# A change to a kernel

A Trainium2 kernel in Tile. Each change is traced through the code before it is run; then its result is given, and at the end why.

## The inputs

From the reference program:

~~~python
D_MODEL = 1024
BATCH = 1
SEQ = 1024
DEPTH = 1
DEC_BATCH = 8
DEC_SEQ = 8
PAST_LEN = 4096
PAGE_SIZE = 128
HEAD_DIM = 64
CONV_WIDTH = 3
A_WIDTH = D_MODEL // 4
B_HEADS = (3 * D_MODEL // 8) // HEAD_DIM
C_Q_HEADS = (3 * D_MODEL // 8) // HEAD_DIM
C_KV_HEADS = C_Q_HEADS // 3
B_WIDTH = B_HEADS * HEAD_DIM
C_WIDTH = C_Q_HEADS * HEAD_DIM
C_KV_WIDTH = C_KV_HEADS * HEAD_DIM
MIX_WIDTH = A_WIDTH + B_WIDTH + C_WIDTH
IN_WIDTH = 3 * A_WIDTH + 3 * B_WIDTH + C_WIDTH + 2 * C_KV_WIDTH
DILATIONS = ((128, 1), (512, 4), (2048, 16))
B_WINDOW_MAX = 2048
C_WINDOW = 128
BLOCK = 128
D_FF = -(-8 * D_MODEL // (3 * 256)) * 256
EPS = 1e-6
ATTN_SCALE = HEAD_DIM ** -0.5
kernel_name = "hybrid_conv_dilated_swa_decoder_step"
_drawn_inputs = setup_inputs
def setup_inputs(seed: int = 0) -> dict:
    key = jax.random.key(seed)
    ks = iter(jax.random.split(key, 32))
    nrm = lambda shape, scale=1.0: jax.random.normal(next(ks), shape, jnp.float32) * scale
    wb = min(B_WINDOW_MAX, PAST_LEN)
    wc = min(C_WINDOW, PAST_LEN)
    return {
        "x_prompt": nrm((BATCH, SEQ, D_MODEL)),
        "x_sample": nrm((DEC_BATCH, DEC_SEQ, D_MODEL)),
        "state_conv": nrm((DEPTH, DEC_BATCH, CONV_WIDTH - 1, A_WIDTH)),
        "cache_b_k": nrm((DEPTH, DEC_BATCH, wb, B_HEADS, HEAD_DIM)),
        "cache_b_v": nrm((DEPTH, DEC_BATCH, wb, B_HEADS, HEAD_DIM)),
        "cache_c_k": nrm((DEPTH, DEC_BATCH, wc, C_KV_HEADS, HEAD_DIM)),
        "cache_c_v": nrm((DEPTH, DEC_BATCH, wc, C_KV_HEADS, HEAD_DIM)),
        "c_prompt": nrm((BATCH, D_MODEL)),
        "c_sample": nrm((DEC_BATCH, D_MODEL)),
        "w_mod": nrm((DEPTH, D_MODEL, 6 * D_MODEL), 0.5 * D_MODEL ** -0.5),
        "b_mod": nrm((DEPTH, 6 * D_MODEL), 0.02),
        "norm_mix": 1.0 + nrm((DEPTH, D_MODEL), 0.02),
        "norm_ffn": 1.0 + nrm((DEPTH, D_MODEL), 0.02),
        "w_in": nrm((DEPTH, D_MODEL, IN_WIDTH), D_MODEL ** -0.5),
        "conv_w": nrm((DEPTH, CONV_WIDTH, A_WIDTH), CONV_WIDTH ** -0.5),
        "sinks": nrm((DEPTH, C_Q_HEADS)),
        "w_out": nrm((DEPTH, MIX_WIDTH, D_MODEL), MIX_WIDTH ** -0.5),
        "w_gate_up": nrm((DEPTH, D_MODEL, 2 * D_FF), D_MODEL ** -0.5),
        "w_down": nrm((DEPTH, D_FF, D_MODEL), D_FF ** -0.5),
        "norm_final": 1.0 + nrm((D_MODEL,), 0.02),
    }
def setup_inputs(seed=0):
    import zlib
    import numpy as np
    out = dict(_drawn_inputs(seed))
    spreads = {}
    factors = {'norm_ffn': 8.0, 'sinks': 8.0, 'norm_final': 2.833}
    for name, (base, spread) in spreads.items():
        noise = np.random.default_rng([zlib.crc32(name.encode()), seed]).standard_normal(out[name].shape)
        drawn = base * np.exp(spread * noise) if base else spread * noise
        out[name] = __import__('jax').numpy.asarray(drawn.astype(out[name].dtype))
    for name, factor in factors.items():
        out[name] = (out[name] * factor).astype(out[name].dtype)
    return out
~~~

## The kernel

This version passes the check below. Parts that the changes do not touch are left out, as marked.

~~~python
# ... lines 1 to 3 stand in the diff
from concourse import mybir
F32 = mybir.dt.float32
F32R = mybir.dt.float32r
AF = mybir.ActivationFunctionType
OP = mybir.AluOpType
PSUM = bass.MemoryType.PSUM
D = 1024
KC = 8
SEQ = 1024
NS = 64
T = SEQ + NS
# ... lines 15 to 28 stand in the diff
            st(name="act", bufs=1) as actp, st(name="stream", bufs=1) as stream, \
            st(name="psum", bufs=1, space=PSUM) as psum:
        _build(nc, tc, d, cst, rows, actp, stream, psum)
# ... lines 32 to 37 stand in the diff
    def row(name):
# ... lines 39 to 55 stand in the diff
                dst, src = state["copies"].pop(0)
                S.dma_start(dst, src)
    for p in range(3):
        for q in range(4):
            sl = slice(32 * q, 32 * q + 32)
            state["copies"].append((d["bk_a"][p, sl], d["bk1"][p, sl]))
            state["copies"].append((d["bk_b"][p, sl], d["bk0"][p, sl, :, 8:]))
    for b in range(DB):
        state["copies"].append((d["bv_a"][b], d["bv1"][b]))
# ... lines 65 to 92 stand in the diff
    csil = cst.tile([128, KC, 9], F32, name="csil")
    S.activation(csil, cT, AF.Silu)
    csp = cst.tile([128, KC, 18], F32R, name="csp")
    S.activation(csp[:, :, 0:9], csil, AF.Copy)
    V.tensor_tensor(csp[:, :, 9:18], csil, csp[:, :, 0:9].bitcast(F32), op=OP.subtract)
    smp = {}
    for n in ("kc", "vc", "qc0", "qc1", "qc2", "k0", "q0", "v0", "k1", "q1", "v1", "k2", "q2", "v2"):
        smp[n] = cst.tile([128, NS], F32, name="smp_" + n)
    mixs = [cst.tile([128, NS], F32, name=f"mixs{i}") for i in range(8)]
    def bc(ap):
        return ap.to_broadcast([128, DB, DS])
    def bi(ap):
        return ap.rearrange("p (b i) -> p b i", b=DB)
    def modb(blk):
# ... lines 107 to 127 stand in the diff
            if s in (1, 4):
                gcol = gT[:, (0 if s == 1 else 8) + k:(0 if s == 1 else 8) + k + 1]
                V.tensor_scalar(MOD[:, blk, :], ps2[:, j * 16:j * 16 + 9], biasT[:, blk:blk + 1], gcol,
                                op0=OP.add, op1=OP.mult)
            else:
                V.tensor_scalar(MOD[:, blk, :], ps2[:, j * 16:j * 16 + 9], biasT[:, blk:blk + 1], None,
                                op0=OP.add)
    def mm3(ps, sp, kcs, a, n, koff=0, first=True, last=True, acol=None):
        m = len(kcs)
        for j, (wk, ak) in enumerate(kcs):
            w_hi, w_lo = sp(0, wk), sp(1, wk)
            PE.matmul(ps[:, :n], lhsT=w_hi, rhs=a(0, ak), start=first and j == 0, stop=False)
            PE.matmul(ps[:, :n], lhsT=w_hi, rhs=a(1, ak), start=False, stop=False)
            PE.matmul(ps[:, :n], lhsT=w_lo, rhs=a(0, ak), start=False, stop=last and j == m - 1)
    def wsel(sp):
        w = sp.rearrange("p h (k c) -> p h k c", c=128)
        return lambda h, k: w[:, h, k, :]
    def asel(acts, g):
# ... lines 146 to 201 stand in the diff
            ins = evac(ps, g)
        return ins
# ... lines 204 to 210 stand in the diff
            evac_plain(gps[b][g], g, r, smp[name])
    mix = [None] * 8
    with tc.tile_pool(name="attn", bufs=1) as at:
        maskB = at.tile([128, SEQ], F32, name="maskB")
        SP.dma_start(maskB, d["maskB"])
        maskC = at.tile([128, 256], F32, name="maskC")
        SP.dma_start(maskC, d["maskC"])
        def kv_stacks(kn, vn):
            kr, vr = prow[kn], prow[vn]
            KH = []
            KL = at.tile([128, SEQ], F32R, tag="KL", bufs=1, name="KL")
            for hd in range(2):
                kh = at.tile([128, SEQ], F32R, tag="KH", bufs=2, name="KH")
# ... lines 224 to 230 stand in the diff
            for q in range(2):
                ps = ps_tile("t")
                for k in range(4):
                    PE.transpose(ps[:, k * 128:(k + 1) * 128], vr[:, (q * 4 + k) * 128:(q * 4 + k + 1) * 128],
                                 ident)
                pv = ps.rearrange("p (k h d) -> p k h d", k=4, h=2)
                S.activation(Vt[:, q * 4:q * 4 + 4, :, 0, :], pv, AF.Copy)
# ... lines 238 to 240 left out
        def attend(qn, stacks, mixrow, sinks=None):
            qr = prow[qn]
            KH, KL, Vt = stacks
            windowed = sinks is not None
            for hd in range(2):
                o = 64 * hd
                for j in range(4):
# ... lines 248 to 254 stand in the diff
                        i = 2 * j + qi
                        k0 = max(0, i - 1) if windowed else 0
                        nk = (i + 1 - k0) * 128
                        Sb = at.tile([128, 1024], F32, tag="S", bufs=3, name="Sb")
                        st = at.tile([128, 8], F32, tag="st", bufs=4, name="st")
                        if nk <= 512:
                            segs = [(0, nk)]
# ... lines 262 to 265 left out
                        moff = (256 - nk) if windowed else (7 - i) * 128
                        mk = maskC if windowed else maskB
                        for si, (s0, sn) in enumerate(segs):
                            ps = ps_tile("s")
                            kk = slice(k0 * 128 + s0, k0 * 128 + s0 + sn)
                            qsl = slice(qi * 128, qi * 128 + 128)
                            PE.matmul(ps[:, :sn], lhsT=QS[:, qsl], rhs=KH[hd][:, kk], start=True, stop=False)
# ... lines 273 to 291 stand in the diff
                        P.append((Sb, k0))
                    po = ps_tile("o")
                    if windowed:
                        todo = [(2 * j, (0, 1)), (2 * j + 1, (1,))]
                        if j:
# ... lines 297 to 302 left out
                    for ch in chunks:
                        pt = ps_tile("t")
                        col, lay = 0, []
                        for kb, qis in ch:
                            lay.append((kb, col, qis))
                            for qi in qis:
                                Sb, k0 = P[qi]
# ... lines 310 to 314 left out
                        for kb, c0, qis in lay:
                            w = 128 * len(qis)
                            q0 = 128 * qis[0]
                            for hl in range(2):
                                PE.matmul(po[:, q0:q0 + w], lhsT=Vt[:, kb, hd].rearrange("p a b -> p (a b)"),
                                          rhs=PT[:, hl, c0:c0 + w], start=(nmm == 0),
                                          stop=(nmm == 2 * len(todo) - 1))
                                nmm += 1
# ... lines 323 to 336 stand in the diff
            for x, nm in enumerate(("k", "q", "v")):
                proj_plain(5 + 3 * p + x, f"{nm}{p}")
            SP.dma_start(d["bk_p"][p], prow[f"k{p}"][:, :SEQ])
            SP.dma_start(d["bv_p"][p], prow[f"v{p}"][:, :SEQ])
            SP.dma_start(d["bk_n"][p], smp[f"k{p}"])
            SP.dma_start(d["bv_n"][p], smp[f"v{p}"])
# ... lines 343 to 345 left out
        for a in range(2):
# ... lines 347 to 367 left out
            def ev_g(ps, g):
                c0, n = GRP[g]
                m = min(n, SEQ - c0)
                ins = V.tensor_tensor(cv[:, c0:c0 + m], cv[:, c0:c0 + m], ps[:, :m], op=OP.mult)
                if g == 2:
                    ins = V.tensor_tensor(mixs[a], cv[:, SEQ:], ps[:, m:n], op=OP.mult)
# ... lines 374 to 377 left out
    for g, (c0, n) in enumerate(GRP):
# ... lines 379 to 388 left out
    with tc.tile_pool(name="samp", bufs=1) as sm:
# ... lines 390 to 394 left out
        qd = QD.rearrange("p (b x) -> p b x", x=16)
        def spread_q(s):
            for hd in range(2):
                o = 64 * hd
                src = bi(smp[s][o:o + 64, :])
# ... lines 400 to 407 stand in the diff
            ps = ps_tile("t")
            for x, nme in enumerate(names):
                PE.transpose(ps[:NS, x * 128:(x + 1) * 128], smp[nme], ident)
            vn = sm.tile([NS, w], F32, name="vn_" + names[0])
            S.activation(vn, ps[:NS, :w], AF.Copy)
            return vn
        maskCS = sm.tile([128, 192], F32, name="maskCS")
# ... lines 415 to 422 left out
        for j in range(3):
            spread_q(f"qc{j}")
            ps = ps_tile("s")
            for b in range(DB):
                PE.matmul(ps[:, :128], lhsT=QZ[:, b * 128:(b + 1) * 128], rhs=kcc[:, b, :],
                          start=(b == 0), stop=(b == DB - 1))
            PE.matmul(ps[:, 128:192], lhsT=QD, rhs=smp["kc"], start=True, stop=True)
# ... lines 430 to 436 stand in the diff
            PE.transpose(pt[:, :128], Sb[:, :128], ident)
            PE.transpose(pt[:NS, 128:256], Sb[:, 128:192], ident)
            S.activation(PTc[:, :, j * 16:j * 16 + 16], pt[:, :128].rearrange("p (b x) -> p b x", b=DB), AF.Copy)
            S.activation(PTcn[:, :, j * 16:j * 16 + 16], pt[:NS, 128:256].rearrange("p (b x) -> p b x", b=DB),
                         AF.Copy)
        for b in range(DB):
            po = ps_tile("s")
# ... lines 444 to 447 left out
            if b == 0:
                pc = ps_tile("t")
# ... lines 450 to 459 left out
        for p in range(3):
            spread_q(f"q{p}")
            Sb = sm.tile([128, 1344], F32, tag="Ss", bufs=1, name="Ss")
            st = sm.tile([128, 8], F32, tag="st", bufs=4, name="st")
            for t in range(6):
                ps = ps_tile("s")
                if t < 5:
                    n = 256
                    for bh in range(2):
                        kt = sm.tile([128, 4, 256], F32, tag="kv", bufs=3, name="kt")
                        src = d["bk0"][p, :, bh * 4:bh * 4 + 4, t * 256:(t + 1) * 256] if t < 4 else \
                            d["bk1"][p, :, bh * 4:bh * 4 + 4, 768:1024]
                        SP.dma_start(kt, src)
                        for b4 in range(4):
                            b = bh * 4 + b4
                            PE.matmul(ps[:, :256], lhsT=QZ[:, b * 128:(b + 1) * 128], rhs=kt[:, b4, :],
                                      start=(b == 0), stop=(b == DB - 1))
                else:
# ... lines 478 to 485 stand in the diff
                nb = 4 if q < 2 else 2
                for x in range(nb):
                    kt = q * 4 + x
                    PE.transpose(pt[:, x * 128:(x + 1) * 128], Sb[:, kt * 128:(kt + 1) * 128], ident)
                ptv = pt.rearrange("p (k b x) -> p k b x", k=4, b=DB)
                for x in range(nb):
                    (S.activation(PT[:, q * 4 + x, :, p * 16:p * 16 + 16], ptv[:, x], AF.Copy) if x % 2 == 0
# ... lines 493 to 496 left out
        for b in range(DB):
            po = ps_tile("s")
            for q in range(5):
                vt = sm.tile([128, 2, 384], F32, tag="kv", bufs=3, name="vt")
                if q < 4:
                    src = d["bv0"][b, q * 256:(q + 1) * 256, :]
                else:
                    src = d["bv1"][b, 768:1024, :]
# ... lines 505 to 511 left out
            pb = ps_tile("t")
            for p in range(3):
                PE.transpose(pb[:, p * 48:(p + 1) * 48], ob[:, p * 128:(p + 1) * 128], ident[:48, :48])
            for p in range(3):
                for hd in range(2):
                    o = 64 * hd
# ... lines 518 to 524 stand in the diff
        S.activation(mx[2][:, 0, k, m2:n], mixs[k], AF.Copy)
        V.tensor_tensor(mx[2][:, 1, k, m2:n], mixs[k], mx[2][:, 0, k, m2:n].bitcast(F32), op=OP.subtract)
    with tc.tile_pool(name="ffn", bufs=1) as ff:
        def tmp():
            return ff.tile([128, 364], F32, tag="tmp", bufs=4, name="tmp")
        def add_gated(m, g, ps, gate):
            c0, n = GRP[g]
            k = min(n, SEQ - c0)
            ins = V.scalar_tensor_tensor(x1[m][:, c0:c0 + k], ps[:, :k], MOD[:, gate + m, 0:1],
                                         x1[m][:, c0:c0 + k], op0=OP.mult, op1=OP.add)
            if g == 2:
                t = ff.tile([128, NS], F32, tag="ts", bufs=2, name="ts")
                V.tensor_tensor(bi(t), bi(ps[:, k:n]), modb(gate + m), op=OP.mult)
                ins = V.tensor_tensor(x1[m][:, SEQ:], x1[m][:, SEQ:], t, op=OP.add)
# ... lines 539 to 555 stand in the diff
            c0, n = GRP[g]
            m = min(n, SEQ - c0)
            r = rstd(g)
            h2[g] = act_tile()
            for k in range(KC):
                t = tmp()
# ... lines 562 to 564 left out
                if g == 2:
                    V.tensor_tensor(bi(t[:, m:n]), bi(t[:, m:n]), modb(32 + k), op=OP.mult)
                    V.tensor_tensor(bi(t[:, m:n]), bi(t[:, m:n]), modb(24 + k), op=OP.add)
                S.activation(h2[g][:, 0, k, :n], t[:, :n], AF.Copy)
                G.tensor_tensor(h2[g][:, 1, k, :n], t[:, :n], h2[g][:, 0, k, :n].bitcast(F32),
                                op=OP.subtract)
# ... lines 571 to 577 stand in the diff
                    add_gated(m, g, ps, 16)
            for g in gs:
                second_norm(g)
        for f0, nf in FF_GROUPS:
            last = f0 + nf == NFF
# ... lines 583 to 596 stand in the diff
                    mm3(ps, wsel(w), ALLK, asel(h2, g), n)
                    V.tensor_tensor(u[:, c0:c0 + n], u[:, c0:c0 + n], ps[:, :n], op=OP.mult)
                    S.activation(hh[:, 0, c0:c0 + n], u[:, c0:c0 + n], AF.Copy)
                    V.tensor_tensor(hh[:, 1, c0:c0 + n], u[:, c0:c0 + n], hh[:, 0, c0:c0 + n].bitcast(F32),
                                    op=OP.subtract)
                hid.append(hh)
            def down(w, mo, m, g):
                c0, n = GRP[g]
                ps = ps_tile("g")
                wv = w.rearrange("p h (m k c) -> p h m k c", k=nf, c=128)
                mm3(ps, lambda hl, k: wv[:, hl, mo, k, :], [(k, k) for k in range(nf)],
                    lambda hl, k: hid[k][:, hl, c0:c0 + n], n)
# ... lines 609 to 620 stand in the diff
                    r = rstd(g)
                    for k in range(KC):
                        V.scalar_tensor_tensor(x1[k][:, c0:c0 + n], x1[k][:, c0:c0 + n], gT[:, 16 + k:17 + k],
                                               r[:, :n], op0=OP.mult, op1=OP.mult)
                        (SP if k % 2 else S).dma_start(d["yT"][k][:, c0:c0 + n], x1[k][:, c0:c0 + n])
def _w_blocks(w, cols):
    return np.stack([w[:, c].reshape(8, 128, 128).transpose(1, 0, 2).reshape(128, 1024) for c in cols])
def _c_head_cols(base):
    return [np.concatenate([base + 64 * j + np.arange(64), base + 64 * (3 + j) + np.arange(64)]) for j in range(3)]
def _tables():
    q = np.arange(128)[:, None]
    c = np.arange(1024)[None, :]
# ... lines 633 to 643 stand in the diff
    pos = np.concatenate([16 * (half0 // 8) + half0 % 8, 16 * (96 + np.arange(256) // 8) + 8 + np.arange(256) % 8])
    dist = 2048 + ri[:, None] - pos[None, :]
    cnt = ((dist <= 128).astype(int) + ((dist <= 512) & (dist % 4 == 0)) + ((dist <= 2048) & (dist % 16 == 0)))
    nb, nj = np.arange(64) // 8, np.arange(64) % 8
    dn = ri[:, None] - nj[None, :]
    ok = (rb[:, None] == nb[None, :]) & (dn >= 0)
# ... lines 650 to 656 stand in the diff
                ident=np.eye(128, dtype=np.float32))
def _chunks(v, n):
    return v.reshape(n, 128).T
def _mod_blocks():
    return [(k, 8 + k) for k in range(8)] + [(16 + 2 * k, 17 + 2 * k) for k in range(4)] + \
        [(24 + k, 32 + k) for k in range(8)] + [(40 + 2 * k, 41 + 2 * k) for k in range(4)]
def kernel(**inputs):
# ... lines 664 to 667 left out
    w_in = a["w_in"][0]
    ar = np.arange(128)
    cols = [2304 + ar, 2432 + ar] + _c_head_cols(1920)
# ... lines 671 to 675 left out
    w_out = a["w_out"][0][perm]
    gu, dn = a["w_gate_up"][0], a["w_down"][0]
    wm = a["w_mod"][0].reshape(2, 4, 128, 48, 128)
    wmod = np.stack([wm[:, :, :, list(t), :].transpose(0, 2, 1, 3, 4).reshape(2, 128, 1024) for t in _mod_blocks()])
# ... lines 680 to 685 left out
    arrays = dict(
        xT=np.concatenate([a["x_prompt"][0].T, a["x_sample"].reshape(64, 1024).T], axis=1).reshape(8, 128, T),
        cT=np.concatenate([a["c_prompt"], a["c_sample"]], axis=0).T.reshape(8, 128, 9).transpose(1, 0, 2),
        bT=_chunks(a["b_mod"][0], 48),
        gT=np.concatenate([_chunks(a[n].reshape(-1), 8) for n in ("norm_mix", "norm_ffn", "norm_final")], axis=1),
        convw=a["conv_w"][0].reshape(3, 2, 128).transpose(2, 1, 0),
        convs=a["state_conv"][0].reshape(8, 2, 2, 128).transpose(2, 3, 0, 1),
        sinkB=np.broadcast_to(sk[None, :], (128, 6)),
        sinkS=np.stack([sk[np.array([j, 3 + j])][(np.arange(128) // 8) % 2] for j in range(3)], axis=1),
        wmod=wmod,
        w_in=_w_blocks(w_in, cols),
        w_out=_w_blocks(w_out, [128 * m + ar for m in range(8)]),
        w_gu=np.stack([_w_blocks(gu, [128 * f + ar, DFF + 128 * f + ar]) for f in range(NFF)]),
        w_dn=dn[:2560].reshape(5, 4, 128, 4, 2, 128).transpose(0, 3, 2, 4, 1, 5).reshape(5, 4, 128, 1024),
        w_dl=dn[2560:].reshape(2, 128, 2, 4, 128).transpose(2, 1, 3, 0, 4).reshape(2, 128, 1024),
# ... lines 701 to 709 left out
                cck_o=(8, 120, 128), ccv_o=(8, 120, 128))
    nc = bacc.Bacc("TRN2", target_bir_lowering=False, num_devices=1)
    d = {}
    for k, v in arrays.items():
# ... lines 714 to 720 stand in the diff
    y = o["yT"].reshape(1024, T).T
    y_p, y_s = y[:SEQ].reshape(1, 1024, 1024), y[SEQ:].reshape(8, 8, 1024)
    conv_p = o["conv_p"].reshape(256, 2).T.reshape(1, 1, 2, 256)
    conv_s = o["conv_s"].reshape(256, 8, 2).transpose(1, 2, 0).reshape(1, 8, 2, 256)
    def prompt(t, hds):
        return t.reshape(hds * 64, -1).T.reshape(1, 1, -1, hds, 64)
# ... lines 727 to 730 left out
        return np.stack([av, bvv], axis=2).reshape(1, 8, 2048, 6, 64)
# ... lines 732 to 738 left out
    return tuple(np.ascontiguousarray(t) for t in res)
~~~

## The check

Each version is built for the chip and then run in the instruction-level simulator with its race detector on. The run must end, and the outputs must be finite and agree with the reference within bounds. A version can fail by a data race, a semaphore race, a deadlock, NaN or inf, wrong values, a read of memory that it has not written, or a refusal by the build. The simulator fills memory that was never written with NaN and refuses most reads of bytes that still belong to an earlier tile. Tile gives a tile its slot at its first write; tiles of one tag take their slots in the order in which the code first writes them, while other ready work may be reordered; a deadlock over slots is found when the kernel is built. The race detector takes semaphore waits and drains, with what follows from them, as order. Queue order serves between TensorE's matmuls and transposes, except in the row-tile case below; on another engine it does not order a compute instruction's write after an earlier compute instruction's read, whatever the distance. It also counts as data races, when nothing orders them, two engines on one PSUM bank and 32-partition quadrant, reads included; two matmuls from different row tiles of one tiling mode into one bank and quadrant; and two Pool instructions in which different Q7 cores both read or both write the same 16 partitions, the cores being counted from each operand's start partition. A wait on an engine's compute instruction covers its earlier compute instructions. Most reads of SBUF or PSUM bytes last written under another tensor's name are refused, padding included.

## Change 1, to the kernel above

~~~diff
--- before.py
+++ after.py
@@ -1,3 +1,4 @@
+from contextlib import ExitStack
 import numpy as np
 import concourse.bass as bass
 import concourse.tile as tile
@@ -15,14 +16,15 @@
 DB = 8
 DS = 8
 WB = 2048
+NWHOLE = 4
+LEAD = 3
+MODX = (0, 2, 4)
 DFF = 2816
 NFF = DFF // 128
 EPS = 1e-6
-NEG = -1.0e30
+BIG = 1.0e30
 GRP = ((0, 364), (364, 362), (726, 362))
 FF_GROUPS = ((0, 4), (4, 4), (8, 4), (12, 4), (16, 4), (20, 2))
-class Ctx:
-    pass
 def build(nc, tc, d):
     st = tc.tile_pool
     with st(name="const", bufs=1) as cst, st(name="rows", bufs=1) as rows, \
@@ -32,6 +34,8 @@
 def _build(nc, tc, d, cst, rows, actp, stream, psum):
     V, S, G, PE, SP = nc.vector, nc.scalar, nc.gpsimd, nc.tensor, nc.sync
     state = {"n": 0, "copies": []}
+    start = ExitStack()
+    stp = start.enter_context(tc.tile_pool(name="start", bufs=1))
     def ps_tile(tag):
         bufs = {"g": 3, "s": 2, "t": 2, "o": 1}[tag]
         return psum.tile([128, 512], F32, tag=tag, bufs=bufs, name="ps_" + tag)
@@ -39,17 +43,16 @@
         return rows.tile([128, T], F32, tag="row", bufs=10, name=name)
     def act_tile():
         return actp.tile([128, 2, KC, 364], F32R, tag="act", bufs=3, name="act")
-    def split(src, cols, pool=None, tag="w", rb=3, sb=2, sub=None):
-        pool = pool or stream
-        raw = pool.tile([128, 1024], F32, tag=tag + "raw", bufs=rb, name=tag + "raw")
+    def halves(raw, cols, pool, tag, bufs, sub):
+        sp = pool.tile([128, 2, 1024], F32R, tag=tag, bufs=bufs, name=tag)
+        S.activation(sp[:, 0, :cols], raw[:, :cols], AF.Copy)
+        sub.tensor_tensor(sp[:, 1, :cols], raw[:, :cols], sp[:, 0, :cols].bitcast(F32), op=OP.subtract)
+        return sp
+    def split(src, cols=1024, sub=None):
+        raw = stream.tile([128, 1024], F32, tag="wraw", bufs=3, name="wraw")
         SP.dma_start(raw[:, :cols], src)
-        sp = pool.tile([128, 2, 1024], F32R, tag=tag + "sp", bufs=sb, name=tag + "sp")
-        S.activation(sp[:, 0, :cols], raw[:, :cols], AF.Copy)
         state["n"] += 1
-        eng = sub or (G if state["n"] % 2 else V)
-        eng.tensor_tensor(sp[:, 1, :cols], raw[:, :cols], sp[:, 0, :cols].bitcast(F32),
-                          op=OP.subtract)
-        return sp
+        return halves(raw, cols, stream, "wsp", 2, sub or (G if state["n"] % 2 else V))
     def next_copy(after):
         if state["copies"]:
             with tc.issue_after(after.ins):
@@ -65,28 +68,38 @@
         state["copies"].append((d["bv_b"][b], d["bv0"][b, 8:]))
     state["copies"].append((d["cck_o"], d["cckn"][:, 8:]))
     state["copies"].append((d["ccv_o"], d["ccvn"][:, 8:]))
+    cT = cst.tile([128, KC, 9], F32, name="cT")
+    S.dma_start(cT, d["cT"])
+    xr = [row(f"x{k}") for k in range(KC)]
+    mraw = {}
+    def mod_load(t, pool, bufs, tag="mraw"):
+        mraw[t] = []
+        for half in range(2):
+            r = pool.tile([128, 1024], F32, tag=tag, bufs=bufs, name=tag)
+            SP.dma_start(r, d["wmod"][t, half])
+            mraw[t].append(r)
+    for k in range(KC):
+        if k in MODX:
+            mod_load(MODX.index(k), stp, 6)
+        SP.dma_start(xr[k], d["xT"][k])
     ident = cst.tile([128, 128], F32, name="ident")
     SP.dma_start(ident, d["ident"])
     sel = cst.tile([18, 9], F32, name="sel")
     SP.dma_start(sel, d["sel"])
-    cT = cst.tile([128, KC, 9], F32, name="cT")
-    SP.dma_start(cT, d["cT"])
     biasT = cst.tile([128, 48], F32, name="biasT")
-    SP.dma_start(biasT, d["bT"])
+    G.dma_start(biasT, d["bT"])
     gT = cst.tile([128, 24], F32, name="gT")
-    SP.dma_start(gT, d["gT"])
+    G.dma_start(gT, d["gT"])
     convw = cst.tile([128, 2, 3], F32, name="convw")
-    SP.dma_start(convw, d["convw"])
+    G.dma_start(convw, d["convw"])
     sinkB = cst.tile([128, 6], F32, name="sinkB")
-    SP.dma_start(sinkB, d["sinkB"])
+    G.dma_start(sinkB, d["sinkB"])
     sinkS = cst.tile([128, 3], F32, name="sinkS")
-    SP.dma_start(sinkS, d["sinkS"])
-    ones = cst.tile([128, 128], F32, name="ones")
+    G.dma_start(sinkS, d["sinkS"])
+    ones = cst.tile([128, 1], F32, name="ones")
     V.memset(ones, 1.0)
-    epst = cst.tile([128, 1], F32, name="epst")
-    V.memset(epst, EPS)
-    V.tensor_scalar(sinkB, sinkB, 8.0, None, op0=OP.mult)
-    V.tensor_scalar(sinkS, sinkS, 8.0, None, op0=OP.mult)
+    V.tensor_scalar(sinkB, sinkB, -1.0, None, op0=OP.mult)
+    V.tensor_scalar(sinkS, sinkS, -1.0, None, op0=OP.mult)
     for s in (1, 4):
         V.tensor_scalar(biasT[:, s * 8:s * 8 + 8], biasT[:, s * 8:s * 8 + 8], 1.0, None, op0=OP.add)
     MOD = cst.tile([128, 48, 9], F32, name="MOD")
@@ -107,21 +120,26 @@
         return MOD[:, blk, 1:9][:, :, None].to_broadcast([128, DB, DS])
     MOD_TILES = [(k, 8 + k) for k in range(8)] + [(16 + 2 * k, 17 + 2 * k) for k in range(4)] + \
                 [(24 + k, 32 + k) for k in range(8)] + [(40 + 2 * k, 41 + 2 * k) for k in range(4)]
-    def mod_tile(t, pool, rb, sb, tag="m"):
+    def mod_tile(t, pool, sb, whole, sub, tag="msp"):
         ps = ps_tile("o")
-        for half in range(2):
-            sp = split(d["wmod"][t, half], 1024, pool=pool, tag=tag, rb=rb, sb=sb, sub=V)
-            w = sp.rearrange("p h (k c) -> p h k c", k=4)
+        for half, raw in enumerate(mraw.pop(t)):
+            if not whole:
+                sp = halves(raw, 1024, pool, tag, sb, sub).rearrange("p h (k c) -> p h k c", k=4)
             for k in range(4):
                 kc = half * 4 + k
+                if whole:
+                    PE.matmul(ps[:9, :256], lhsT=csil[:, kc, :], rhs=raw[:, k * 256:(k + 1) * 256],
+                              start=(kc == 0), stop=(kc == 7))
+                    continue
                 for h in range(2):
-                    PE.matmul(ps[:18, :256], lhsT=csp[:, kc, :], rhs=w[:, h, k, :],
+                    PE.matmul(ps[:18, :256], lhsT=csp[:, kc, :], rhs=sp[:, h, k, :],
                               start=(kc == 0 and h == 0), stop=(kc == 7 and h == 1))
+        m = 9 if whole else 18
         ev = cst.tile([18, 256], F32, tag="modev", bufs=2, name="modev")
-        S.activation(ev, ps[:18, :256], AF.Copy)
+        S.activation(ev[:m], ps[:m, :256], AF.Copy)
         ps2 = ps_tile("t")
         for j in range(2):
-            PE.matmul(ps2[:, j * 16:j * 16 + 9], lhsT=ev[:, j * 128:(j + 1) * 128], rhs=sel,
+            PE.matmul(ps2[:, j * 16:j * 16 + 9], lhsT=ev[:m, j * 128:(j + 1) * 128], rhs=sel[:m],
                       start=True, stop=True)
         for j, blk in enumerate(MOD_TILES[t]):
             s, k = divmod(blk, 8)
@@ -146,56 +164,74 @@
         n = GRP[g][1]
         return lambda h, k: acts[g][:, h, k, :n]
     ALLK = [(k, k) for k in range(KC)]
+    def inv_rms(pool, sums, n):
+        v = pool.tile([128, n], F32, tag="ir_v", bufs=2, name="ir_v")
+        y = pool.tile([128, n], F32, tag="ir_y", bufs=2, name="ir_y")
+        t = pool.tile([128, n], F32, tag="ir_t", bufs=2, name="ir_t")
+        V.tensor_scalar(v, sums, 1.0 / D, EPS, op0=OP.mult, op1=OP.add)
+        S.activation(y, v, AF.Sqrt)
+        V.reciprocal(y, y)
+        V.tensor_mul(t, y, y)
+        V.tensor_mul(t, t, v)
+        V.tensor_scalar(t, t, -0.5, 1.5, op0=OP.mult, op1=OP.add)
+        V.tensor_mul(y, y, t)
+        return y
     h = [act_tile() for _ in range(3)]
-    with tc.tile_pool(name="start", bufs=1) as stp:
-        xr = []
-        for k in range(KC):
-            r = row(f"x{k}")
-            (SP if k % 2 == 0 else S).dma_start(r, d["xT"][k])
-            xr.append(r)
-        acc, sq = row("acc"), row("sq")
-        S.activation(acc, xr[0], AF.Square)
-        for k in range(1, KC):
-            S.activation(sq, xr[k], AF.Square)
-            V.tensor_add(acc, acc, sq)
+    w0 = split(d["w_in"][0])
+    w1 = split(d["w_in"][1])
+    acc = stp.tile([128, 1152], F32, name="acc0")
+    G.memset(acc[:, T:], 1.0)
+    S.activation(acc[:, :T], xr[0], AF.Square)
+    for k in range(1, KC):
+        sq = row("sq")
+        S.activation(sq, xr[k], AF.Square)
+        V.tensor_add(acc[:, :T], acc[:, :T], sq)
+    for k in range(LEAD):
+        if k not in mraw:
+            mod_load(k, stp, 6)
+        mod_tile(k, stp, 3, k < NWHOLE, G if k % 2 else V)
+    pss = ps_tile("g")
+    for t in range(9):
+        PE.matmul(pss[:, t:t + 1], lhsT=acc[:, t * 128:(t + 1) * 128], rhs=ones, start=True, stop=True)
+    rr = inv_rms(stp, pss[:, :9], 9)
+    rrow = row("rrow")
+    for g in range(3):
+        ps = ps_tile("g")
+        for t in range(3):
+            PE.matmul(ps[:, t * 128:(t + 1) * 128], lhsT=rr[:, 3 * g + t:3 * g + t + 1].to_broadcast([128, 128]),
+                      rhs=ident, start=True, stop=True)
+        n = min(384, T - 384 * g)
+        S.activation(rrow[:, 384 * g:384 * g + n], ps[:, :n], AF.Copy)
+    gps = [[ps_tile("g") for _ in range(3)], [ps_tile("s"), ps_tile("s"), ps_tile("t")]]
+    for k in range(KC):
+        if k + LEAD < KC:
+            t = k + LEAD
+            mod_load(t, stp, 6)
+            mod_tile(t, stp, 3, t < NWHOLE, G if t % 2 else V)
+        r = xr[k]
+        (V if k % 2 == 0 else G).tensor_mul(r, r, rrow)
+        V.tensor_scalar(r[:, :SEQ], r[:, :SEQ], MOD[:, 8 + k, 0:1], MOD[:, k, 0:1],
+                        op0=OP.mult, op1=OP.add)
+        V.tensor_tensor(bi(r[:, SEQ:]), bi(r[:, SEQ:]), modb(8 + k), op=OP.mult)
+        V.tensor_tensor(bi(r[:, SEQ:]), bi(r[:, SEQ:]), modb(k), op=OP.add)
         for g, (c0, n) in enumerate(GRP):
-            ps = ps_tile("g")
-            PE.matmul(ps[:, :n], lhsT=ones, rhs=acc[:, c0:c0 + n], start=True, stop=True)
-            S.activation(sq[:, c0:c0 + n], ps[:, :n], AF.Sqrt, scale=1.0 / D, bias=epst[:, 0:1])
-            V.reciprocal(sq[:, c0:c0 + n], sq[:, c0:c0 + n])
-        for k in range(KC):
-            (V if k % 2 else G).tensor_mul(xr[k], xr[k], sq)
-        w0 = split(d["w_in"][0], 1024)
-        w1 = split(d["w_in"][1], 1024)
-        gps = [[ps_tile("g") for _ in range(3)], [ps_tile("s"), ps_tile("s"), ps_tile("t")]]
-        for k in range(KC):
-            mod_tile(k, stp, 4, 3)
-            r = xr[k]
-            V.tensor_scalar(r[:, :SEQ], r[:, :SEQ], MOD[:, 8 + k, 0:1], MOD[:, k, 0:1],
-                            op0=OP.mult, op1=OP.add)
-            V.tensor_tensor(bi(r[:, SEQ:]), bi(r[:, SEQ:]), modb(8 + k), op=OP.mult)
-            V.tensor_tensor(bi(r[:, SEQ:]), bi(r[:, SEQ:]), modb(k), op=OP.add)
-            for g, (c0, n) in enumerate(GRP):
-                S.activation(h[g][:, 0, k, :n], r[:, c0:c0 + n], AF.Copy)
-                (V if k % 2 else G).tensor_tensor(h[g][:, 1, k, :n], r[:, c0:c0 + n],
-                                h[g][:, 0, k, :n].bitcast(F32), op=OP.subtract)
-            for b, w in enumerate((w0, w1)):
-                for g in range(3):
-                    mm3(gps[b][g], wsel(w), [(k, k)], asel(h, g), GRP[g][1],
-                        first=(k == 0), last=(k == 7))
-    def evac_plain(ps, g, r, s):
+            S.activation(h[g][:, 0, k, :n], r[:, c0:c0 + n], AF.Copy)
+            (V if k % 2 else G).tensor_tensor(h[g][:, 1, k, :n], r[:, c0:c0 + n],
+                                              h[g][:, 0, k, :n].bitcast(F32), op=OP.subtract)
+        for b, w in enumerate((w0, w1)):
+            for g in range(3):
+                mm3(gps[b][g], wsel(w), [(k, k)], asel(h, g), GRP[g][1],
+                    first=(k == 0), last=(k == 7))
+    start.close()
+    def evac_plain(ps, g, r, s, scale=1.0):
         c0, n = GRP[g]
         m = min(n, SEQ - c0)
-        eng = S if g != 1 else V
-        if eng is S:
-            ins = S.activation(r[:, c0:c0 + m], ps[:, :m], AF.Copy)
-        else:
-            ins = V.tensor_copy(r[:, c0:c0 + m], ps[:, :m])
+        ins = S.activation(r[:, c0:c0 + m], ps[:, :m], AF.Copy, scale=scale)
         if g == 2:
-            ins = S.activation(s, ps[:, m:n], AF.Copy)
+            ins = S.activation(s, ps[:, m:n], AF.Copy, scale=scale)
         return ins
     def proj(blk, evac):
-        w = split(d["w_in"][blk], 1024)
+        w = split(d["w_in"][blk])
         for g in range(3):
             ps = ps_tile("g")
             mm3(ps, wsel(w), ALLK, asel(h, g), GRP[g][1])
@@ -204,7 +240,8 @@
     prow = {}
     def proj_plain(blk, name):
         r = prow[name] = row("p_" + name)
-        next_copy(proj(blk, lambda ps, g: evac_plain(ps, g, r, smp[name])))
+        scale = -0.125 if name[0] == "q" else 1.0
+        next_copy(proj(blk, lambda ps, g: evac_plain(ps, g, r, smp[name], scale)))
     for b, name in ((0, "kc"), (1, "vc")):
         r = prow[name] = row("p_" + name)
         for g in range(3):
@@ -224,7 +261,7 @@
                 o = 64 * hd
                 S.activation(kh[o:o + 64, :], kr[o:o + 64, :SEQ], AF.Copy)
                 G.dma_start(kh[64 - o:128 - o, :], kh[o:o + 64, :])
-                V.tensor_tensor(KL[o:o + 64, :], kr[o:o + 64, :SEQ], kh[o:o + 64, :].bitcast(F32),
+                G.tensor_tensor(KL[o:o + 64, :], kr[o:o + 64, :SEQ], kh[o:o + 64, :].bitcast(F32),
                                 op=OP.subtract)
                 KH.append(kh)
             Vt = at.tile([128, 8, 2, 2, 64], F32R, tag="V", bufs=1, name="Vt")
@@ -248,7 +285,7 @@
                     QS = at.tile([128, 256], F32R, tag="QS", bufs=3, name="QS")
                     qsrc = qr[o:o + 64, 256 * j:256 * j + 256]
                     S.activation(QS[o:o + 64, :], qsrc, AF.Copy)
-                    V.tensor_tensor(QS[64 - o:128 - o, :], qsrc, QS[o:o + 64, :].bitcast(F32),
+                    G.tensor_tensor(QS[64 - o:128 - o, :], qsrc, QS[o:o + 64, :].bitcast(F32),
                                     op=OP.subtract)
                     P = []
                     for qi in range(2):
@@ -273,19 +310,18 @@
                             PE.matmul(ps[:, :sn], lhsT=QS[o:o + 64, qsl], rhs=KL[o:o + 64, kk],
                                       start=False, stop=True)
                             if si == 0:
-                                init = sinks[hd] if windowed else -3.0e38
+                                init = sinks[hd] if windowed else 3.0e38
                             else:
                                 init = st[:, 0:1]
                             V.tensor_tensor_reduce(Sb[:, s0:s0 + sn], ps[:, :sn], mk[:, moff + s0:moff + s0 + sn],
-                                                   scale=1.0, scalar=init, op0=OP.add, op1=OP.max,
+                                                   scale=1.0, scalar=init, op0=OP.add, op1=OP.min,
                                                    accum_out=st[:, si:si + 1])
                         m = st[:, len(segs) - 1:len(segs)]
-                        V.tensor_scalar(st[:, 2:3], m, -0.125, None, op0=OP.mult)
                         ne = nk
                         if windowed:
-                            V.tensor_copy(Sb[:, nk:nk + 1], sinks[hd])
+                            G.tensor_copy(Sb[:, nk:nk + 1], sinks[hd])
                             ne = nk + 1
-                        S.activation(Sb[:, :ne], Sb[:, :ne], AF.Exp, scale=0.125, bias=st[:, 2:3],
+                        S.activation(Sb[:, :ne], Sb[:, :ne], AF.Exp, scale=-1.0, bias=m,
                                      accum_out=st[:, 3:4])
                         V.reciprocal(st[:, 4:5], st[:, 3:4])
                         V.tensor_scalar(Sb[:, :nk], Sb[:, :nk], st[:, 4:5], None, op0=OP.mult)
@@ -323,14 +359,13 @@
                     tmp = at.tile([64, 256], F32, tag="fold", bufs=2, name="fold")
                     S.activation(tmp, po[64:128, :256], AF.Copy)
                     V.tensor_tensor(mixrow[o:o + 64, 256 * j:256 * j + 256], po[0:64, :256], tmp, op=OP.add)
-        for j in range(3):
-            proj_plain(2 + j, f"qc{j}")
         SP.dma_start(d["ck_p"], prow["kc"][:, SEQ - 128:SEQ])
         SP.dma_start(d["cv_p"], prow["vc"][:, SEQ - 128:SEQ])
         SP.dma_start(d["kc_n"], smp["kc"])
         SP.dma_start(d["vc_n"], smp["vc"])
         stacks = kv_stacks("kc", "vc")
         for j in range(3):
+            proj_plain(2 + j, f"qc{j}")
             mix[5 + j] = row(f"mixC{j}")
             attend(f"qc{j}", stacks, mix[5 + j], [sinkB[:, j:j + 1], sinkB[:, 3 + j:4 + j]])
         for p in range(3):
@@ -400,8 +435,7 @@
                 V.tensor_copy(qz[o:o + 64, :, 8 * hd:8 * hd + 8], src)
                 V.tensor_copy(qd[o:o + 64, :, 8 * hd:8 * hd + 8], src)
         def softmax(Sb, n, st, mcol):
-            V.tensor_scalar(st[:, 5:6], mcol, -0.125, None, op0=OP.mult)
-            S.activation(Sb[:, :n], Sb[:, :n], AF.Exp, scale=0.125, bias=st[:, 5:6], accum_out=st[:, 6:7])
+            S.activation(Sb[:, :n], Sb[:, :n], AF.Exp, scale=-1.0, bias=mcol, accum_out=st[:, 6:7])
             V.reciprocal(st[:, 7:8], st[:, 6:7])
             V.tensor_scalar(Sb[:, :n], Sb[:, :n], st[:, 7:8], None, op0=OP.mult)
         def new_values(names, w):
@@ -430,7 +464,7 @@
             Sb = sm.tile([128, 193], F32, tag="Sc", bufs=2, name="Sc")
             st = sm.tile([128, 8], F32, tag="st", bufs=4, name="st")
             V.tensor_tensor_reduce(Sb[:, :192], ps[:, :192], maskCS, scale=1.0, scalar=sinkS[:, j:j + 1],
-                                   op0=OP.add, op1=OP.max, accum_out=st[:, 0:1])
+                                   op0=OP.add, op1=OP.min, accum_out=st[:, 0:1])
             V.tensor_copy(Sb[:, 192:193], sinkS[:, j:j + 1])
             softmax(Sb, 193, st, st[:, 0:1])
             pt = ps_tile("t")
@@ -478,8 +512,8 @@
                     n = 64
                     PE.matmul(ps[:, :64], lhsT=QD, rhs=smp[f"k{p}"], start=True, stop=True)
                 V.tensor_tensor_reduce(Sb[:, t * 256:t * 256 + n], ps[:, :n], maskS[:, t * 256:t * 256 + n],
-                                       scale=1.0, scalar=(st[:, (t - 1) % 2:(t - 1) % 2 + 1] if t else -3.0e38),
-                                       op0=OP.add, op1=OP.max, accum_out=st[:, t % 2:t % 2 + 1])
+                                       scale=1.0, scalar=(st[:, (t - 1) % 2:(t - 1) % 2 + 1] if t else 3.0e38),
+                                       op0=OP.add, op1=OP.min, accum_out=st[:, t % 2:t % 2 + 1])
             softmax(Sb, 1344, st, st[:, 1:2])
             for q in range(3):
                 pt = ps_tile("t")
@@ -518,7 +552,8 @@
                     c = p * 48 + p * 16 + hd * 8
                     V.tensor_copy(mixs[2 + p][o:o + 64, b * 8:b * 8 + 8], pb[o:o + 64, c:c + 8])
         for t in range(8, 24):
-            mod_tile(t, stream, 3, 2, tag="w")
+            mod_load(t, stream, 3, "wraw")
+            mod_tile(t, stream, 2, False, G if t % 2 else V, "wsp")
     m2 = SEQ - GRP[2][0]
     for k in ORDER:
         n = GRP[2][1]
@@ -539,17 +574,21 @@
             return ins
         def rstd(g):
             c0, n = GRP[g]
-            acc = tmp()
+            acc = ff.tile([128, 384], F32, tag="acc", bufs=2, name="acc")
+            G.memset(acc[:, n:], 1.0)
             S.activation(acc[:, :n], x1[0][:, c0:c0 + n], AF.Square)
             for k in range(1, KC):
                 sq = tmp()
                 S.activation(sq[:, :n], x1[k][:, c0:c0 + n], AF.Square)
-                V.tensor_add(acc[:, :n], acc[:, :n], sq[:, :n])
-            ps = ps_tile("s")
-            PE.matmul(ps[:, :n], lhsT=ones, rhs=acc[:, :n], start=True, stop=True)
-            r = ff.tile([128, 364], F32, tag="rstd", bufs=2, name="rstd")
-            S.activation(r[:, :n], ps[:, :n], AF.Sqrt, scale=1.0 / D, bias=epst[:, 0:1])
-            V.reciprocal(r[:, :n], r[:, :n])
+                G.tensor_add(acc[:, :n], acc[:, :n], sq[:, :n])
+            ps = ps_tile("t")
+            for t in range(3):
+                PE.matmul(ps[:, t:t + 1], lhsT=acc[:, t * 128:(t + 1) * 128], rhs=ones, start=True, stop=True)
+            y = inv_rms(ff, ps[:, :3], 3)
+            r = ps_tile("s")
+            for t in range(3):
+                PE.matmul(r[:, t * 128:(t + 1) * 128], lhsT=y[:, t:t + 1].to_broadcast([128, 128]), rhs=ident,
+                          start=True, stop=True)
             return r
         h2 = [None] * 3
         def second_norm(g):
@@ -571,7 +610,7 @@
         OK = [(k, k) for k in ORDER]
         for gs in ((0, 1), (2,)):
             for m in range(KC):
-                w = split(d["w_out"][m], 1024)
+                w = split(d["w_out"][m])
                 for g in gs:
                     ps = ps_tile("g")
                     mm3(ps, wsel(w), OK, asel(mx, g), GRP[g][1])
@@ -583,14 +622,14 @@
             hid = []
             for f in range(f0, f0 + nf):
                 u = row("u_ff")
-                w = split(d["w_gu"][f, 0], 1024)
+                w = split(d["w_gu"][f, 0])
                 for g, (c0, n) in enumerate(GRP):
                     ps = ps_tile("g")
                     mm3(ps, wsel(w), ALLK, asel(h2, g), n)
                     ins = S.activation(u[:, c0:c0 + n], ps[:, :n], AF.Silu)
                 next_copy(ins)
                 next_copy(ins) if f < 8 else None
-                w = split(d["w_gu"][f, 1], 1024)
+                w = split(d["w_gu"][f, 1])
                 hh = ff.tile([128, 2, T], F32R, tag="hid", bufs=5, name="hid")
                 for g, (c0, n) in enumerate(GRP):
                     ps = ps_tile("g")
@@ -609,12 +648,12 @@
                 add_gated(m, g, ps, 40)
             if not last:
                 for mp in range(4):
-                    w = split(d["w_dn"][f0 // 4, mp], 1024)
+                    w = split(d["w_dn"][f0 // 4, mp])
                     for mo in range(2):
                         for g in range(3):
                             down(w, mo, 2 * mp + mo, g)
             else:
-                ws = [split(d["w_dl"][q], 1024) for q in range(2)]
+                ws = [split(d["w_dl"][q]) for q in range(2)]
                 for g, (c0, n) in enumerate(GRP):
                     for m in range(KC):
                         down(ws[m // 4], m % 4, m, g)
@@ -633,11 +672,11 @@
     dist = q - c + 896
     cnt = ((dist >= 0) & (dist <= 128)).astype(int) + ((dist >= 0) & (dist <= 512) & (dist % 4 == 0)) + \
         ((dist >= 0) & (dist <= 2048) & (dist % 16 == 0))
-    lut = np.array([NEG, 0.0, 8 * np.log(2.0), 8 * np.log(3.0)], np.float32)
+    lut = np.array([BIG, 0.0, -np.log(2.0), -np.log(3.0)], np.float32)
     maskB = lut[cnt]
     c = np.arange(256)[None, :]
     dist = 128 + q - c
-    maskC = np.where((dist >= 0) & (dist < 128), 0.0, NEG).astype(np.float32)
+    maskC = np.where((dist >= 0) & (dist < 128), 0.0, BIG).astype(np.float32)
     r = np.arange(128)
     rb, ri = r // 16, r % 8
     half0 = np.arange(1024)
@@ -650,7 +689,7 @@
     cn = np.where(ok, 1 + (dn % 4 == 0) + (dn % 16 == 0), 0)
     maskS = np.concatenate([lut[cnt], lut[cn]], axis=1)
     pc = np.arange(128)[None, :]
-    maskCS = np.concatenate([np.where(pc > ri[:, None], 0.0, NEG), np.where(ok, 0.0, NEG)], axis=1)
+    maskCS = np.concatenate([np.where(pc > ri[:, None], 0.0, BIG), np.where(ok, 0.0, BIG)], axis=1)
     sel = (np.arange(18)[:, None] % 9 == np.arange(9)[None, :])
     f = lambda a: np.ascontiguousarray(a.astype(np.float32))
     return dict(maskB=f(maskB), maskC=f(maskC), maskS=f(maskS), maskCS=f(maskCS), sel=f(sel),
@@ -714,7 +753,7 @@
         d[k] = nc.dram_tensor("in_" + k, v.shape, mybir.dt.from_np(v.dtype), kind="ExternalInput").ap()
     for k, s in outs.items():
         d[k] = nc.dram_tensor("out_" + k, s, F32, kind="ExternalOutput").ap()
-    with tile.TileContext(nc) as tc:
+    with tile.TileContext(nc, schedule_with_timeline_sim=True) as tc:
         build(nc, tc, d)
     r = run_bass_kernel_spmd(nc, [{"in_" + k: v for k, v in arrays.items()}], core_ids=[0]).results[0]
     o = {k: r["out_" + k] for k in outs}
~~~

### Trace

1. Hunks, in order.
   - Header: adds `ExitStack`, `NWHOLE = 4`, `LEAD = 3`, `MODX`. `NEG` becomes `BIG`.
   - `_build`: the `start` pool is opened early.
   - `halves`/`split`: tags "wraw" (3) and "wsp" (2). `mod_load` uses "mraw" (6) and `mod_tile` "msp" (3).
   - Constants: small loads move to the Pool queue, `ones` is [128,1], sinks are multiplied by -1.
   - `mod_tile`: whole fp32 path for t < 4.
   - First norm: `acc0` [128,1152], `inv_rms`, `rrow`, PSUM "g".
   - `evac_plain`: `scale`, -0.125 for q names.
   - Attention: `KL` and `QS` subtractions and the sink copy move to G. Max becomes min. `proj_plain` moves into the j loop.
   - Sample attention: same sign change.
   - `rstd`: new sums, result stays in PSUM "s".
   - Tables: signs flipped. `TileContext` gets `schedule_with_timeline_sim=True`.

2. Modulation loads. `MODX.index(k)` gives t = 0, 1, 2 at k = 0, 2, 4, so six "mraw" tiles fill six slots. `mod_tile(0..2)` pops them. In the main loop k=0 loads t=3 into slots that tile 0 frees, k=4 loads t=7, and k=5..7 load nothing. Every t in 0..7 is loaded once. No cycle: the matmuls that free a slot need only older tiles.

3. Whole path. `ps[:9,:256]` sums eight fp32 products. Then `lhsT=ev[:m, ...]`, `rhs=sel[:m]` with m=9. `sel` is `arange(18) % 9 == arange(9)`, so its first nine rows are the identity, and `ev[:9]` is written just before. For t=4..7, m=18 as before. This closes.

4. First norm. Column t of `pss` holds the sums for tokens 128t..128t+127. t=8 reads columns 1024..1151, of which 1088..1151 come from `G.memset(acc[:, T:], 1.0)`. Each `start=True` clears bits and not data, as the Trainium skill's PSUM page says, and no column is accumulated into later. Broadcasting `rr[:, c:c+1]` against `ident` gives out[m,n] = rr[n]. The evacuations are 384, 384 and 320 columns, 1088 in all. `inv_rms` gives y(1.5 - 0.5vy²), a correct Newton step.

5. Slots. Rows: eight `x`, then `sq` alternates over two slots, then `rrow`. PSUM stays 3+2+2+1 = 8 banks. In the loop `gps` holds three "g", two "s" and one "t". `mod_tile` rotates the other "t" and "o".

6. Space in the start phase, bytes per partition: rows 43520, act 69888, stream 28672, const about 11552, start 24576+24576+4608 plus under 400 for `inv_rms`. The sum is about 207776 against about 212,800. It fits. In `ffn`, `acc` (3072) and six small tiles replace `rstd` (2912), while `ones` shrinks by 480.

7. Is the sign change complete? Scores are now -s/8, masks are +1e30 or -ln(count), the sink is -sink, and the initial value is 3e38 with `OP.min`. `exp(-x + m)` with m the minimum equals exp(s - max). The old factor 8 on sinks and logs cancelled 0.125 and is gone on both. `name[0] == "q"` matches `qc0`, `qc1`, `qc2`, `q0`, `q1` and `q2` only, rows and `smp` alike. In the sample part t=5 ends in `st[:,1:2]`, which is passed. This closes.

8. `rstd` returns a PSUM tile with 384 written columns; readers take 364 or 362. The final `V.scalar_tensor_tensor` has one PSUM tensor input, which is legal. The lines of `second_norm` that read `r` are left out, so their engine is not judged.

9. Pool operands that start away from partition 0. New lines: `G.tensor_tensor(KL[o:o + 64, :], kr[o:o + 64, :SEQ], ...)` and `G.tensor_tensor(QS[64 - o:128 - o, :], qsrc, ...)`. Cores are counted from each operand's start partition, so `KL[64:128]` at hd=1 is read and written by cores 0..3. With o=0 the `QS` write to partitions 64..127 is also by cores 0..3. A full-height Pool instruction reaches partitions 64..127 with cores 4..7. Is there such a neighbour with no wait between?

10. Windowed, hd=0, j=0: the `QS` subtraction writes partitions 64..127 with cores 0..3. The next Pool instruction in the code is `G.tensor_copy(Sb[:, nk:nk + 1], sinks[hd])`, at qi=0, nk=128. It writes column 128 of all 128 partitions, with cores 4..7 on 64..127. Its data are `sinkB`, negated long before, and a column that `V.tensor_tensor_reduce` (columns 0..127) does not write. So it needs no wait on the reduce, nor through it on the matmul that needed `QS`. A slot wait for `Sb` is for earlier users of its bytes, and covers the earlier compute instructions of those users' engines.

11. A second pair. After `KL[64:128]` (cores 0..3) comes the split for `qc0`, the third call, so `state["n"]` is 3 and the engine is G. That full-height subtraction waits on ScalarE's high half and on the raw DMA. Neither follows from completion of the `KL` subtraction. It reads and writes 64..127 with cores 4..7.

12. Does Pool queue order close either pair? The Trainium skill's GPSIMD page says that consecutive Pool instructions are no barrier between the cores, and that a core starts N+1 when its own share of N is done. Cores 4..7 have no share of the 64-partition instructions. The check counts different cores both writing the same 16 partitions as a race. What remains open is whether it does so for different bytes; its wording names partitions only.

13. Do earlier Pool operations conflict too? The `w0` and, for even k, `h` subtractions reach partition 64 with cores 4..7, but matmuls consume them, then the evacuation, then `kh`, and `KL` waits on `kh`. That chain orders them. The Pool instructions that come after the offset ones in steps 10 and 11 lack it.

14. Weighing. Values, signs, space and slots hold. The fault met first is the Pool core overlap in `kv_stacks` and `attend`, created by moving half-height, partition-shifted subtractions from VectorE to Pool beside full-height Pool work. The forecast is a data race, with real doubt over whether the detector or the generated waits spare these pairs.

Verdict before the run: it fails with a data race (chance of passing: 42 in 100).

### Result

The version passed the check.

## Why change 1 passed

A near version was refused by the build:

~~~text
ValueError: Not enough space for pool "attn" with 54.75 kb per partition, max_allocated=0 in MemoryType.SB. There was 53.3125 kb per partition left
  Pool allocated at kernel.py:236
  line 743, in kernel: build(nc, tc, d)
  line 29, in build: with st(name="const", bufs=1) as cst, st(name="rows", bufs=1) as rows, \
~~~

From that version to this one (the hunks that bear on the fault; 14 others are left out):

~~~diff
--- before.py
+++ after.py
@@ -34,4 +35,6 @@
     V, S, G, PE, SP = nc.vector, nc.scalar, nc.gpsimd, nc.tensor, nc.sync
     state = {"n": 0, "copies": []}
+    start = ExitStack()
+    stp = start.enter_context(tc.tile_pool(name="start", bufs=1))
     def ps_tile(tag):
         bufs = {"g": 3, "s": 2, "t": 2, "o": 1}[tag]
@@ -170,44 +178,50 @@
         return y
     h = [act_tile() for _ in range(3)]
-    with tc.tile_pool(name="start", bufs=1) as stp:
-        acc = cst.tile([128, 1152], F32, name="acc0")
-        G.memset(acc[:, T:], 1.0)
-        S.activation(acc[:, :T], xr[0], AF.Square)
-        for k in range(1, KC):
-            sq = row("sq")
-            S.activation(sq, xr[k], AF.Square)
-            V.tensor_add(acc[:, :T], acc[:, :T], sq)
-        pss = ps_tile("g")
-        for t in range(9):
-            PE.matmul(pss[:, t:t + 1], lhsT=acc[:, t * 128:(t + 1) * 128], rhs=ones, start=True, stop=True)
-        rr = inv_rms(stp, pss[:, :9], 9)
-        rrow = row("rrow")
-        for g in range(3):
-            ps = ps_tile("g")
-            for t in range(3):
-                PE.matmul(ps[:, t * 128:(t + 1) * 128], lhsT=rr[:, 3 * g + t:3 * g + t + 1].to_broadcast([128, 128]),
-                          rhs=ident, start=True, stop=True)
-            n = min(384, T - 384 * g)
-            S.activation(rrow[:, 384 * g:384 * g + n], ps[:, :n], AF.Copy)
-        for k in range(KC):
-            (V if k % 2 else G).tensor_mul(xr[k], xr[k], rrow)
-        w0 = split(d["w_in"][0], 1024)
-        w1 = split(d["w_in"][1], 1024)
-        gps = [[ps_tile("g") for _ in range(3)], [ps_tile("s"), ps_tile("s"), ps_tile("t")]]
-        for k in range(KC):
-            mod_tile(k, stp, 6, 3, whole=k < NWHOLE)
-            r = xr[k]
-            V.tensor_scalar(r[:, :SEQ], r[:, :SEQ], MOD[:, 8 + k, 0:1], MOD[:, k, 0:1],
-                            op0=OP.mult, op1=OP.add)
-            V.tensor_tensor(bi(r[:, SEQ:]), bi(r[:, SEQ:]), modb(8 + k), op=OP.mult)
-            V.tensor_tensor(bi(r[:, SEQ:]), bi(r[:, SEQ:]), modb(k), op=OP.add)
-            for g, (c0, n) in enumerate(GRP):
-                S.activation(h[g][:, 0, k, :n], r[:, c0:c0 + n], AF.Copy)
-                (V if k % 2 else G).tensor_tensor(h[g][:, 1, k, :n], r[:, c0:c0 + n],
-                                h[g][:, 0, k, :n].bitcast(F32), op=OP.subtract)
-            for b, w in enumerate((w0, w1)):
-                for g in range(3):
-                    mm3(gps[b][g], wsel(w), [(k, k)], asel(h, g), GRP[g][1],
-                        first=(k == 0), last=(k == 7))
+    w0 = split(d["w_in"][0])
+    w1 = split(d["w_in"][1])
+    acc = stp.tile([128, 1152], F32, name="acc0")
+    G.memset(acc[:, T:], 1.0)
+    S.activation(acc[:, :T], xr[0], AF.Square)
+    for k in range(1, KC):
+        sq = row("sq")
+        S.activation(sq, xr[k], AF.Square)
+        V.tensor_add(acc[:, :T], acc[:, :T], sq)
+    for k in range(LEAD):
+        if k not in mraw:
+            mod_load(k, stp, 6)
+        mod_tile(k, stp, 3, k < NWHOLE, G if k % 2 else V)
+    pss = ps_tile("g")
+    for t in range(9):
+        PE.matmul(pss[:, t:t + 1], lhsT=acc[:, t * 128:(t + 1) * 128], rhs=ones, start=True, stop=True)
+    rr = inv_rms(stp, pss[:, :9], 9)
+    rrow = row("rrow")
+    for g in range(3):
+        ps = ps_tile("g")
+        for t in range(3):
+            PE.matmul(ps[:, t * 128:(t + 1) * 128], lhsT=rr[:, 3 * g + t:3 * g + t + 1].to_broadcast([128, 128]),
+                      rhs=ident, start=True, stop=True)
+        n = min(384, T - 384 * g)
+        S.activation(rrow[:, 384 * g:384 * g + n], ps[:, :n], AF.Copy)
+    gps = [[ps_tile("g") for _ in range(3)], [ps_tile("s"), ps_tile("s"), ps_tile("t")]]
+    for k in range(KC):
+        if k + LEAD < KC:
+            t = k + LEAD
+            mod_load(t, stp, 6)
+            mod_tile(t, stp, 3, t < NWHOLE, G if t % 2 else V)
+        r = xr[k]
+        (V if k % 2 == 0 else G).tensor_mul(r, r, rrow)
+        V.tensor_scalar(r[:, :SEQ], r[:, :SEQ], MOD[:, 8 + k, 0:1], MOD[:, k, 0:1],
+                        op0=OP.mult, op1=OP.add)
+        V.tensor_tensor(bi(r[:, SEQ:]), bi(r[:, SEQ:]), modb(8 + k), op=OP.mult)
+        V.tensor_tensor(bi(r[:, SEQ:]), bi(r[:, SEQ:]), modb(k), op=OP.add)
+        for g, (c0, n) in enumerate(GRP):
+            S.activation(h[g][:, 0, k, :n], r[:, c0:c0 + n], AF.Copy)
+            (V if k % 2 else G).tensor_tensor(h[g][:, 1, k, :n], r[:, c0:c0 + n],
+                                              h[g][:, 0, k, :n].bitcast(F32), op=OP.subtract)
+        for b, w in enumerate((w0, w1)):
+            for g in range(3):
+                mm3(gps[b][g], wsel(w), [(k, k)], asel(h, g), GRP[g][1],
+                    first=(k == 0), last=(k == 7))
+    start.close()
     def evac_plain(ps, g, r, s, scale=1.0):
         c0, n = GRP[g]
~~~

The near version ran out of space at the opening of pool "attn", which coexists with `const`, `rows`, `act` and `stream`. The message gives 54.75 kb needed against 53.3125 kb left, a shortage of 1.4375 kb.

In the near version the norm accumulator is `acc = cst.tile([128, 1152], F32, name="acc0")`. It takes 1152 × 4 = 4608 bytes (4.5 kb) per partition in `const`, which lives to the end of the kernel, though the sums are dead after the first norm.

This version writes `acc = stp.tile([128, 1152], F32, name="acc0")`. `start.close()` runs before `tc.tile_pool(name="attn", bufs=1)` is opened, so those bytes are free by then. The printed hunks alter no `attn` tile and add no persistent one, so 57.8125 kb should be left, about 3 kb spare.

The early `start` pool also fits. It needs 24576 for "mraw", 24576 for "msp", 4608 for `acc0`, and under 400 bytes for the `inv_rms` tiles, about 53 kb of that 57.8125.

The deciding rule, that pools open together must fit the partition, comes from the message. The 208 KiB usable total is the Trainium skill's SBUF figure.

On a chip. No chip run of this version is shown, and a pass in the simulator leaves that open.

The trace in hindsight. The forecast drawn from steps 10 to 12 was wrong. They joined `QS[64 - o:128 - o, :]` to `G.tensor_copy(Sb[:, nk:nk + 1], sinks[hd])`, and `KL[o:o + 64, :]` to the "wsp" subtraction. The core counts in step 9 are right, and each pair writes different tiles. The check as stated names partitions and not bytes, so different tiles alone do not clear a pair. Steps 10 and 11 took both pairs as unordered without seeing the waits that Tile generates or the order in which it issues the instructions, and step 14 rested the forecast on that. The pass shows that no race was reported; it does not show whether waits, issue order or the detector's treatment of different bytes spared these pairs.

Step 6 summed the start phase and looked at `ffn`, but never visited `attn`, the pool for which the near version lacked space. The trace also never asked whether `acc0` outlives `start`. `stp.tile([128, 1152], ...)` and `start.close()` before `attn` answer both.

To carry over. When a change adds or moves a scratch tile, check which pool owns it and whether that pool is closed before the largest later pool opens. Before forecasting a race between two Pool instructions on different Q7 cores, check whether a wait orders them; where none is shown, the forecast stays open.
